# A change to a kernel

A Trainium2 kernel in raw Bass. Each change is traced through the code before it is run; then its result is given, and at the end why.

## The inputs

From the reference program:

~~~python
D_MODEL = 1024
BATCH = 1
SEQ = 256
DEPTH = 2
D_MIX = D_MODEL
DN_HEADS = 4
DN_HEAD_DIM = 128
DN_WIDTH = DN_HEADS * DN_HEAD_DIM
DN_CONV = 4
CHUNK = 64
SC_WIDTH = D_MIX - DN_WIDTH
SC_GROUPS = 4
SC_GROUP_DIM = SC_WIDTH // SC_GROUPS
SC_CONV = 3
D_FF = ((8 * D_MODEL + 3 * 256 - 1) // (3 * 256)) * 256
W_IN_COLS = 4 * DN_WIDTH + 2 * DN_HEADS + 3 * SC_WIDTH
EPS = 1e-6
GRID_W = 64
CTX_LEN = 256
HEAD_DIM = 128
N_HEADS = D_MODEL // HEAD_DIM
N_KV_HEADS = N_HEADS // 4
Q_GROUP = N_HEADS // N_KV_HEADS
Q_BLOCK = 128
ATTN_SCALE = HEAD_DIM ** -0.5
ROPE_THETA = 10000.0
ROPE_PAIRS = HEAD_DIM // 4
CONV_WIDTH = 31
CONV_CH = D_MODEL
POOL_WINDOWS = (2, 4, 8, 16)
POOL_GROUPS = len(POOL_WINDOWS)
POOL_CH = D_MODEL
POOL_GROUP_CH = POOL_CH // POOL_GROUPS
N_BRANCH = 3
D_FF_2 = 2816
FFN_CONV_WIDTH = 3
N_MOD = 6
ATTN_W = N_HEADS * HEAD_DIM
KV_W = N_KV_HEADS * HEAD_DIM
Q_END = ATTN_W
K_END = Q_END + KV_W
V_END = K_END + KV_W
CONV_END = V_END + 2 * CONV_CH
def setup_inputs(seed=0):
    out = dict(first_inputs(seed))
    for name, value in second_inputs(seed + 1).items():
        if name != "x":
            out[name + "_2"] = value
    return out
def setup_inputs(seed=0):
    import zlib
    import numpy as np
    out = dict(_drawn_inputs(seed))
    spreads = {}
    factors = {'dn_norm_g': 5.152,
     'sc_norm_g': 3.256,
     'norm2_g': 3.066,
     'final_norm_g': 2.856,
     'ctx_2': 8.0,
     'c_ctx_2': 4.547,
     'b_ada_2': 5.207,
     'b_in_2': 8.0,
     'q_gain_2': 8.0,
     'k_gain_2': 8.0,
     'conv_dw_b_2': 8.0,
     'conv_ln_g_2': 61.652,
     'conv_ln_b_2': 64.0,
     'conv_pw_b_2': 45.429,
     'pool_scale_2': 7.33,
     'b_out_2': 32.426,
     'ffn_dw_b_2': 23.899}
    for name, (base, spread) in spreads.items():
        noise = np.random.default_rng([zlib.crc32(name.encode()), seed]).standard_normal(out[name].shape)
        drawn = base * np.exp(spread * noise) if base else spread * noise
        out[name] = jnp.asarray(drawn.astype(out[name].dtype))
    for name, factor in factors.items():
        out[name] = (out[name] * factor).astype(out[name].dtype)
    return out
~~~

## The kernel

This version passes the check below. Parts that the changes do not touch are left out, as marked.

~~~python
from contextlib import ExitStack
import concourse.bass as bass
from concourse import mybir
import numpy as np
F32 = mybir.dt.float32
ALU = mybir.AluOpType
ACT = mybir.ActivationFunctionType
AX = mybir.AxisListType
P = 128
D = 1024
KD = D // P
SEQ = 256
CTX = 256
TOK = SEQ + CTX
DEPTH = 2
EPS = 1e-6
LN_EPS = 1e-5
HEADS = 4
CONV = 4
SC_CONV = 3
D_FF = 2816
KF = D_FF // P
W_IN_COLS = 3592
B_AT, SC_AT = 2048, 2056
NE = 2 * HEADS
N_HEADS, KV_HEADS = 8, 2
CW = 31
CPAD = CW // 2
POOLS = (2, 4, 8, 16)
PPAD = max(POOLS) // 2
D_IN = 7680
Q_AT, CONV_AT, GATE_AT, POOL_AT, MIX_AT = 0, 1536, 2560, 3584, 4608
ATTN_SCALE = P ** -0.5
ALPHA = (2 * DEPTH) ** 0.25
GRID_W = 64
ROPE_THETA = 10000.0
N_MOD = 6
PC = 256
SLOTS = 6
BANKS = 4
N_ADA = N_MOD * D // PC
ADA_BANKS = 3
KPARTS = ((0, 8), (8, 8), (16, 6))
P1_BA, P1_QKV, P1_Z, P1_GC, P1_HV, P1_GB, P1_ADA, P1_OUT, P1_FFN, P1_DOWN, P1_ALL = (
    0, 2, 8, 10, 12, 14, 16, 40, 44, 66, 78)
C1_QKV, C1_Z, C1_GC, C1_HV, C1_GB, C1_OUT, C1_FFN, C1_DOWN, C1_ALL = 0, 12, 16, 20, 24, 28, 36, 80, 88
P2_CONV, P2_QKV, P2_POOL, P2_G0, P2_PMIX, P2_G2, P2_PW, P2_G1, P2_OUT, P2_FFN, P2_DOWN, P2_ALL = (
    0, 8, 14, 18, 22, 26, 30, 34, 38, 42, 64, 76)
C2_CONV, C2_QKV, C2_POOL, C2_G0, C2_PMIX, C2_G2, C2_PW, C2_G1, C2_OUT, C2_FFN, C2_DOWN, C2_ALL = (
    0, 16, 28, 36, 44, 52, 60, 68, 76, 84, 128, 136)
P2_AT, C2_AT = DEPTH * P1_ALL, DEPTH * C1_ALL
assert P1_ALL % SLOTS == 0 and C1_ALL % BANKS == 0 and C2_ALL % BANKS == 0
N1_IN, N1_L2, N1_MIX, N1_FFN, N1_ALL = 0, 1, 2, 3, 4
N_FINAL = DEPTH * N1_ALL
V1 = {}
for _name, _n in (("norm1", 8), ("dnw", 48), ("scw", 12), ("dng", 1), ("scg", 4), ("norm2", 8),
                  ("alog", 4), ("dtb", 4), ("ada", 48)):
    V1[_name] = sum(n for _, n in V1.values()), _n
V1_N = sum(n for _, n in V1.values())
V2 = {}
for _name, _n in (("bin", 60), ("qg", 1), ("kg", 1), ("cw", CW * KD), ("cb", 8), ("clg", 8),
                  ("clb", 8), ("pwb", 8), ("psc", 8), ("bout", 8), ("l1g", 8), ("l1b", 8), ("l2g", 8),
                  ("l2b", 8), ("fw", 3 * KF), ("fb", KF)):
    V2[_name] = sum(n for _, n in V2.values()), _n
V2_N = sum(n for _, n in V2.values())
LEVELS = 7
TAB = {}
for _name, _n in (("ident", P), ("upper", P), ("cap", P), ("level", LEVELS * P), ("perm", P), ("cos", SEQ),
                  ("sin", SEQ), ("cnt", len(POOLS) * SEQ), ("one", 1), ("inv_d", 1), ("inv_p", 1), ("eps", 1),
                  ("ln_eps", 1)):
    TAB[_name] = sum(n for _, n in TAB.values()), _n
TAB_N = sum(n for _, n in TAB.values())
def tables():
    m, c = np.meshgrid(np.arange(P), np.arange(P), indexing="ij")
    t = np.arange(SEQ)
    out = {"ident": (m == c), "upper": (m <= c), "cap": np.where(m <= c, 0.0, -3e38)}
    out["level"] = np.concatenate(
        [(m // (2 << s) == c // (2 << s)) & (m % (2 << s) < (1 << s)) & (c % (2 << s) >= (1 << s))
         for s in range(LEVELS)], axis=1)
    half = (c // 32) % 2
    out["perm"] = np.where((half == 0) & (m == c + 32), -1.0, 0.0) + np.where((half == 1) & (m == c - 32), 1.0, 0.0)
    pairs = P // 4
    inv = np.float32(ROPE_THETA) ** (-np.arange(pairs, dtype=np.float32) / np.float32(pairs))
    row, col = (t // GRID_W).astype(np.float32), (t % GRID_W).astype(np.float32)
    ang = np.stack([np.outer(inv, row), np.outer(inv, col)]).astype(np.float32)
    ang = np.repeat(ang[:, None], 2, axis=1).reshape(P, SEQ)
    out["cos"], out["sin"] = np.cos(ang), np.sin(ang)
    cnt = np.stack([np.clip(t - w // 2 + w, 0, SEQ) - np.clip(t - w // 2, 0, SEQ) for w in POOLS])
    out["cnt"] = np.broadcast_to((1.0 / cnt).reshape(1, -1), (P, len(POOLS) * SEQ))
    for name, v in (("one", 1.0), ("inv_d", 1.0 / D), ("inv_p", 1.0 / P), ("eps", EPS), ("ln_eps", LN_EPS)):
        out[name] = np.full((P, 1), v)
    return np.concatenate([out[n].astype(np.float32) for n in TAB], axis=1)
class Order:
    def __init__(self, eng, sem):
        self.eng, self.sem, self.base, self.n, self.outer = eng, sem, 0, 0, []
    def __call__(self, ins):
        self.n += 1
        ins.then_inc(self.sem, 1)
    def wait(self):
        self.eng.wait_ge(self.sem, self.base + self.n)
    def enter(self, i, steps, first=0):
        self.outer.append((self.base, self.n, steps))
        self.base = i * steps + (self.base - first * steps)
    def leave(self, turns):
        base, n, steps = self.outer.pop()
        assert self.n - n == steps, ("steps of a turn", self.n - n, steps)
        self.base, self.n = base, n + steps * turns
def flat(v):
    return v.rearrange("p a b -> p (a b)")
def build(nc, x, ctx_in, cond, vec1, vec_final, vec2, tabs, w_in, w_out, w_gate, w_up, w_down,
          w_ada, w_in2, w_pool, w_pw, w_out2, w_up2, w_down2, out):
    with ExitStack() as ctx:
        def sb(name, cols):
            return ctx.enter_context(nc.sbuf_tensor(name, [P, cols], F32))
        def sem(name):
            return ctx.enter_context(nc.semaphore(name))
        W = sb("W", SLOTS * KD * PC)[:, :].rearrange("p (s k n) -> p s k n", s=SLOTS, k=KD)
        X = sb("X", KD * TOK)[:, :].rearrange("p (k t) -> p k t", k=KD)
        Hn = sb("Hn", KD * TOK)[:, :].rearrange("p (k t) -> p k t", k=KD)
# ... lines 120 to 127 left out
        ARENA = 28100
        arena = sb("arena", ARENA)
        ps = ctx.enter_context(nc.psum_tensor("ps", [P, 8, 512], F32))
        at = [0]
        def take(*dims):
            n = int(np.prod(dims))
            v = arena[:, at[0]:at[0] + n]
            at[0] += n
            assert at[0] <= ARENA, at[0]
            if len(dims) == 2:
                v = v.rearrange("p (a b) -> p a b", b=dims[1])
            if len(dims) == 3:
                v = v.rearrange("p (a b c) -> p a b c", b=dims[1], c=dims[2])
            return v
        def T(name, i=0, n=None):
            a, m = TAB[name]
            return tab[:, a + i:a + i + (n or m)]
        def v1(name, i=0, n=1):
            return p1[:, V1[name][0] + i:V1[name][0] + i + n]
        def v2(L, name, i=0, n=1):
            return p2[:, bass.ds(L * V2_N + V2[name][0] + i, n)]
        ident = T("ident")
        def ada_rows(jj):
            return xpad[0:2, jj % 12, CONV - 1:]
# ... lines 152 to 155 left out
        DT = take(NE, P)
        AT = take(NE, P)
# ... lines 158 to 168 left out
        M = take(NE, P)
        MT = take(NE, P)
        Y = take(NE, P)
# ... lines 172 to 192 left out
        GATES = 3
# ... lines 194 to 207 left out
        vec1_loaded, ctx_loaded = sem("vec1_loaded"), sem("ctx_loaded")
        panel_loaded = [sem(f"panel_loaded{s}") for s in range(SLOTS)]
        panels_done = sem("panels_done")
        drained = [sem(f"drained{b}") for b in range(BANKS)]
        act_order, dve_order, pool_order = sem("act_order"), sem("dve_order"), sem("pool_order")
        squares_ready, sums_ready, root_ready, scale_ready, spread_ready = (
# ... lines 214 to 227 left out
        def done(l, j):
            return l * P1_ALL + (SLOTS + j + 1)
        def out_of(l, c):
            return l * (C1_ALL // BANKS) + (c // BANKS + 2)
        def done2(L, j):
            return P2_AT + L * P2_ALL + SLOTS + j + 1
        def out_of2(L, c):
            return (C2_AT + L * C2_ALL + c) // BANKS + 2
        def rows(w, k0=0, n=KD):
            return w.rearrange("(k p) n -> p k n", p=P)[:, k0:k0 + n, :]
# ... lines 238 to 244 left out
        def width(L):
            return TOK if L == 0 else SEQ
        def streams(v, L):
            return v.rearrange("p (s t) -> p s t", t=SEQ)
        def mod(L, m, k, s):
            a = ((L * N_MOD + m) * KD + k) * 2 + s
            return mods[:, a:a + 1]
        def qk_tiles(L):
            return [(c, t) for c in range(10) for t in range(width(L) // P if c < N_HEADS else TOK // P)]
        def items(L):
            return [(h, t, 0 if t < 2 else SEQ, TOK if t < 2 else CTX) for h in range(N_HEADS) for t in range(width(L) // P)]
        def items_before(L):
            return sum(len(items(n)) for n in range(L))
        O_BANKS = (3, 7)
# ... lines 259 to 267 left out
                def put(j, src):
                    load(at_ + j, at_ + j, src)
                def four(j, first):
                    for n in range(4):
                        put(j + n, wi[:, :, first + n * PC:first + (n + 1) * PC])
# ... lines 273 to 300 left out
        def pool_second(pool):
# ... lines 302 to 304 left out
            for L in range(DEPTH):
                S = width(L) // SEQ
                pool.wait_ge(drained[3], out_of2(L, -1))
                for buf, pad in ((cbuf, CPAD), (pbuf, PPAD)):
                    for a in (0, pad + SEQ):
# ... lines 310 to 312 left out
                for c in range(KD):
                    g = c // 2
                    pool.wait_ge(drained[c % BANKS], out_of2(L, C2_POOL + c))
                    w, size = pbuf[:, c, 0:S, :], 1
                    for n in range(g + 1):
# ... lines 318 to 327 left out
        def act_second(act, order, squares, root):
            def chunk(L, j, c, n):
                act.wait_ge(panels_done, done2(L, j))
                return ps[:, c % BANKS, 0:n]
            for L in range(DEPTH):
                n_tok = width(L)
                S = n_tok // SEQ
                for j in range(4):
                    for c in range(2):
                        src = chunk(L, P2_CONV + 2 * j + 1, 2 + c, n_tok)
                        if j:
                            act.wait_ge(drained[c], out_of2(L, C2_CONV + 4 * (j - 1) + c))
                        act.activation(sg[:, c, 0:n_tok], src, ACT.Sigmoid, bias=v2(L, "bin", 20 + 2 * j + c)).then_inc(drained[2 + c], 1)
                for c in range(12):
                    n = n_tok if c < N_HEADS else TOK
                    dst = qk[:, c, 0:n] if c < 10 else vT[:, c - 10, 0:n]
                    act.activation(dst, chunk(L, P2_QKV + c // 2, c, n), ACT.Identity, bias=v2(L, "bin", c)).then_inc(drained[c % BANKS], 1)
                act.wait_ge(drained[1], out_of2(L, C2_QKV + 9))
                squares(pooled[:, :, 0:n_tok], qk[:, 0:N_HEADS, 0:n_tok])
                squares(ksq, qk[:, N_HEADS:10, :])
                act.wait_ge(pads_ready, 4 * L + 4)
                for c in range(KD):
                    src = streams(chunk(L, P2_POOL + c // 2, c, n_tok), L)
                    act.activation(pbuf[:, c, 0:S, PPAD:PPAD + SEQ], src, ACT.Identity, bias=v2(L, "bin", 28 + c)).then_inc(drained[c % BANKS], 1)
                act.wait_ge(v_turned, L + 1)
                act.activation(flat(vt2), flat(ps[:, 4:6, :]), ACT.Copy).then_inc(v_ready, 1)
                root([SUM2 + S_ALL * L + S_QK], len(qk_tiles(L)))
                todo, a0 = items(L), items_before(L)
                def exp(i):
                    act.wait_ge(max_ready, a0 + i + 1)
                    if i >= 2:
                        act.wait_ge(turn_mm, a0 + i - 1)
                    n = todo[i][3]
                    act.activation(prob[:, i % 2, 0:n], ps[:, 4 + i % 2, 0:n], ACT.Exp, bias=stat[:, 1, i % 4:i % 4 + 1], scale=ATTN_SCALE,
                                   accum_out=stat[:, 2, i % 4:i % 4 + 1]).then_inc(exp_ready, 1)
                def output(i):
                    h, t, _, _ = todo[i]
                    act.wait_ge(o_mm, a0 + i + 1)
                    act.activation(qk[:, h, t * P:(t + 1) * P], ps[:, O_BANKS[i % 2], 0:P], ACT.Copy).then_inc(attn_ready, 1)
# ... lines 367 to 378 left out
                def gates(j, c0, first, nth):
                    for c in range(KD):
                        src = chunk(L, j + c // 2, c0 + c, n_tok)
                        g = 24 * L + KD * nth + c
                        if g >= GATES:
                            act.wait_ge(gated, g - GATES + 1)
                        act.activation(sg[:, g % GATES, 0:n_tok], src, ACT.Sigmoid, bias=v2(L, "bin", first + c)).then_inc(drained[c % BANKS], 1)
                gates(P2_G0, C2_G0, 36, 0)
                for c in range(KD):
                    src = streams(chunk(L, P2_PMIX + c // 2, c, n_tok), L)
                    act.activation(pbuf[:, c, 0:S, PPAD:PPAD + SEQ], src, ACT.Copy, scale=v2(L, "psc", c)).then_inc(drained[c % BANKS], 1)
                gates(P2_G2, C2_G2, 52, 1)
                def variance(nth, s_at, src):
                    act.wait_ge(centred, 3 * L + nth + 1)
                    for k in range(2):
                        squares(pooled[:, 4 * k:4 * k + 4, 0:n_tok], src[:, 4 * k:4 * k + 4, 0:n_tok])
                    root([SUM2 + S_ALL * L + s_at + 1], n_tok // P, "ln_eps")
# ... lines 396 to 399 left out
                for c in range(KD):
                    src = streams(chunk(L, P2_PW + c // 2, c, n_tok), L)
                    act.activation(cbuf[:, c, 0:S, CPAD:CPAD + SEQ], src, ACT.Identity, bias=v2(L, "pwb", c)).then_inc(drained[c % BANKS], 1)
                gates(P2_G1, C2_G1, 44, 2)
                variance(1, S_LN1, X)
# ... lines 405 to 413 left out
        def dve_second(dve, order, invert):
            def chunk(L, j, c, n):
                dve.wait_ge(panels_done, done2(L, j))
                return ps[:, c % BANKS, 0:n]
            dve.sem_inc(aconv_ready, 2)
            for L in range(DEPTH):
                n_tok = width(L)
                S = n_tok // SEQ
# ... lines 422 to 434 left out
                def modulate(n_streams, m):
                    for k in range(KD):
                        for s in range(n_streams):
                            ins = dve.tensor_scalar(Hn[:, k, lo_(s):hi_(s)], X[:, k, lo_(s):hi_(s)], mod(L, m + 1, k, s), mod(L, m, k, s),
                                                    ALU.mult, ALU.add)
                    ins.then_inc(h2_ready, 1)
# ... lines 441 to 445 left out
                for j in range(4):
                    for c in range(2):
                        dve.wait_ge(drained[2 + c], out_of2(L, C2_CONV + 4 * j + 2 + c))
                        k = 2 * j + c
                        dve.scalar_tensor_tensor(out=cbuf[:, k, 0:S, CPAD:CPAD + SEQ], in0=streams(ps[:, c, 0:n_tok], L), scalar=v2(L, "bin", 12 + k),
                                                 in1=streams(sg[:, c, 0:n_tok], L), op0=ALU.add, op1=ALU.mult).then_inc(drained[c], 1)
                dve.wait_ge(drained[1], out_of2(L, C2_CONV + 13))
                dve.wait_ge(pads_ready, 4 * L + 4)
                def depthwise(first, end):
# ... lines 455 to 483 left out
                def maximum(i):
                    s, n = i % 4, todo[i][3]
                    dve.wait_ge(score_mm, a0 + i + 1)
                    order(dve.tensor_reduce(stat[:, 0, s:s + 1], ps[:, 4 + i % 2, 0:n], AX.X, ALU.max))
                    order.wait()
                    dve.tensor_scalar(stat[:, 1, s:s + 1], stat[:, 0, s:s + 1], -ATTN_SCALE, None, ALU.mult).then_inc(max_ready, 1)
# ... lines 490 to 499 left out
                for c in range(KD):
                    g = 24 * L + c
                    dve.wait_ge(drained[c % BANKS], out_of2(L, C2_G0 + c))
                    dve.tensor_tensor(qk[:, c, 0:n_tok], qk[:, c, 0:n_tok], sg[:, g % GATES, 0:n_tok], ALU.mult).then_inc(gated, 1)
                def add_branch(nth, c0, branch):
                    for c in range(KD):
                        g = 24 * L + KD * nth + c
                        dve.wait_ge(drained[c % BANKS], out_of2(L, c0 + c))
                        v = streams(sg[:, g % GATES, 0:n_tok], L)
                        order(dve.tensor_tensor(v, v, branch(c), ALU.mult))
                        order.wait()
                        if g >= KD:
                            dve.wait_ge(gated, g - KD + 1)
                        dve.tensor_tensor(qk[:, c, 0:n_tok], qk[:, c, 0:n_tok], sg[:, g % GATES, 0:n_tok], ALU.add).then_inc(gated, 1)
                depthwise(3, 4)
                dve.drain().then_inc(dw_ready, 1)
                add_branch(1, C2_G2, lambda c: pbuf[:, c, 0:S, PPAD:PPAD + SEQ])
                def centre(nth, s_at, sp_at, src):
                    dve.wait_ge(sums_ready, SUM2 + S_ALL * L + s_at + 1)
                    dve.tensor_copy(scales[:, 0:tiles], ps[:, 7, 0:tiles]).then_inc(scale_ready, 1)
                    dve.wait_ge(spread_ready, SP2 + SP_ALL * L + sp_at + 1)
                    for k in range(KD):
                        ins = dve.tensor_tensor(src[:, k, 0:n_tok], src[:, k, 0:n_tok], ps[:, 4, 0:n_tok], ALU.subtract)
                    ins.then_inc(centred, 1)
                    dve.wait_ge(centred, 3 * L + nth + 1)
                    invert([SUM2 + R_ALL * L + R_CONV + nth], tiles)
                    dve.wait_ge(spread_ready, SP2 + SP_ALL * L + sp_at + 2)
                def layer_norm(nth, s_at, sp_at, gain, bias):
                    centre(nth, s_at, sp_at, X)
                    for k in range(KD):
                        order(dve.tensor_tensor(X[:, k, 0:n_tok], X[:, k, 0:n_tok], ps[:, 5, 0:n_tok], ALU.mult))
                    order.wait()
                    for k in range(KD):
                        order(dve.tensor_scalar(X[:, k, 0:n_tok], X[:, k, 0:n_tok], v2(L, gain, k), v2(L, bias, k), ALU.mult, ALU.add))
                    order.wait()
                def add_gated(j, step, c0, m):
                    for c in range(KD):
                        v = chunk(L, j + c // 2 * step, c0 + c, n_tok)
                        for s in range(S):
                            ins = dve.scalar_tensor_tensor(out=X[:, c, lo_(s):hi_(s)], in0=v[:, lo_(s):hi_(s)], scalar=mod(L, m, c, s),
                                                           in1=X[:, c, lo_(s):hi_(s)], op0=ALU.mult, op1=ALU.add)
                        ins.then_inc(drained[c % BANKS], 1)
                    dve.wait_ge(drained[3], out_of2(L, c0 + 7))
                centre(0, S_CONV, 10, co)
                for k in range(KD):
                    ins = dve.tensor_tensor(co[:, k, 0:n_tok], co[:, k, 0:n_tok], ps[:, 5, 0:n_tok], ALU.mult)
                ins.then_inc(lnorm_ready, 1)
                add_branch(2, C2_G1, lambda c: cbuf[:, c, 0:S, CPAD:CPAD + SEQ])
                add_gated(P2_OUT, 1, C2_OUT, 2)
                layer_norm(1, S_LN1, 12, "l1g", "l1b")
                modulate(S, 3)
                order(dve.memset(abuf[:, :, :, 0:1], 0.0))
                order(dve.memset(abuf[:, :, :, 1 + SEQ:2 + SEQ], 0.0))
                dve.wait_ge(h2_ready, 2 * L + 2)
                order(dve.tensor_scalar(X[:, :, 0:n_tok], X[:, :, 0:n_tok], ALPHA, None, ALU.mult))
                order.wait()
                with dve.Fori(0, KF // 2) as i:
                    order.enter(i, 4)
                    for j in range(3):
                        for c in range(2):
                            src, acc = abuf[:, c, 0:S, j:j + SEQ], streams(sg[:, c, 0:n_tok], L)
                            w = v2(L, "fw", 2 * i + (j * KF + c))
                            if j == 0:
                                dve.wait_ge(drained[c], i + out_of2(L, C2_FFN + c))
                                dve.wait_ge(drained[2 + c], i + out_of2(L, C2_FFN - BANKS + 2 + c))
                                order(dve.tensor_scalar(acc, src, w, v2(L, "fb", 2 * i + c), ALU.mult, ALU.add))
                            else:
                                ins = dve.scalar_tensor_tensor(out=acc, in0=src, scalar=w, in1=acc, op0=ALU.mult, op1=ALU.add)
                                if j == 1:
                                    order(ins)
                                else:
                                    ins.then_inc(aconv_ready, 1)
                        if j < 2:
                            order.wait()
                    for c in range(2):
                        dve.wait_ge(asilu_ready, 2 * i + (2 * (KF // 2) * L + c + 1))
                        dve.wait_ge(panels_done, 2 * i + done2(L, P2_FFN + 1))
                        dve.tensor_tensor(flat(hid2[:, bass.ds(2 * i + c, 1), 0:n_tok]), sg[:, c, 0:n_tok], ps[:, 2 + c, 0:n_tok],
                                          ALU.mult).then_inc(drained[2 + c], 1)
                    order.leave(KF // 2)
                add_gated(P2_DOWN + 2, 3, C2_DOWN, 5)
                layer_norm(2, S_LN2, 14, "l2g", "l2b")
                dve.drain().then_inc(x2_ready, 1)
        def pe_second(pe, sums, spread, panel):
            for L in range(DEPTH):
                n_tok = width(L)
                tiles = n_tok // P
                a_p = P2_AT + L * P2_ALL
                def panel2(j, c, rhs, n=n_tok, turn=0, turn_c=0, **more):
                    panel(a_p + j, turn * 16 + 16 * ((a_p + j) // SLOTS + 1), [turn_c + out_of2(L, c + m - BANKS) for m in range(2)], c,
                          lambda k: rhs[:, k, 0:n], n, **more)
                def four(j, c, rhs):
                    for m in range(4):
                        panel2(j + m, c + 2 * m, rhs)
                def sums2(s_at, src, n=tiles):
                    sums([[src[:, k, t * P:(t + 1) * P] for k in range(KD)] for t in range(n)], T("inv_d"))
                def layer_norm(s_at, src, squares_at):
                    sums2(s_at, src)
                    pe.wait_ge(scale_ready, SUM2 + S_ALL * L + s_at + 1)
                    spread(4, 0, tiles)
                    pe.wait_ge(squares_ready, SQ2 + SQ_ALL * L + squares_at)
                    sums2(s_at + 1, pooled)
                    pe.wait_ge(scale_ready, SUM2 + S_ALL * L + s_at + 2)
                    spread(5, 0, tiles)
                pe.wait_ge(h2_ready, 2 * L + 1)
                for j in range(8):
                    panel2(P2_CONV + j, C2_CONV + 2 * j, Hn)
                for j in range(6):
                    panel2(P2_QKV + j, C2_QKV + 2 * j, Hn, n_tok if j < 4 else TOK)
                four(P2_POOL, C2_POOL, Hn)
                pe.wait_ge(drained[3], out_of2(L, C2_QKV + 11))
                for t in range(4):
                    for v in range(KV_HEADS):
                        e = KV_HEADS * t + v
                        last = pe.transpose(ps[:, 4 + e // 4, e % 4 * P:(e % 4 + 1) * P], vT[:, v, t * P:(t + 1) * P], ident)
                last.then_inc(v_turned, 1)
                pe.wait_ge(squares_ready, SQ2 + SQ_ALL * L + 2)
                cells = qk_tiles(L)
                sums([[(pooled[:, c, :] if c < N_HEADS else ksq[:, c - N_HEADS, :])[:, t * P:(t + 1) * P]] for c, t in cells], T("inv_p"))
                pe.wait_ge(scale_ready, SUM2 + S_ALL * L + S_QK + 1)
                pe.wait_ge(v_ready, L + 1)
                def norm_spread(c):
                    spread(4 + c % 3, cells.index((c, 0)), sum(m == c for m, _ in cells))
                for c in range(3):
                    norm_spread(c)
                for c in range(10):
                    pe.wait_ge(rotated, 10 * L + c + 1)
                    pe.matmul(ps[:, 4 + c % 3, 0:SEQ], T("perm"), qk[:, c, 0:SEQ], start=True, stop=True).then_inc(perm_ready, 1)
                    if c + 3 < 10:
                        pe.wait_ge(rope_done, 10 * L + c + 1)
                        norm_spread(c + 3)
                pe.wait_ge(rope_done, 10 * L + 10)
                pe.wait_ge(drained[3], out_of2(L, C2_POOL + 7))
                todo, a0 = items(L), items_before(L)
                def score(i):
                    h, t, k0, n = todo[i]
                    if i >= 2:
                        pe.wait_ge(exp_ready, a0 + i - 1)
                    pe.matmul(ps[:, 4 + i % 2, 0:n], qk[:, h, t * P:(t + 1) * P], qk[:, N_HEADS + h // (N_HEADS // KV_HEADS), k0:k0 + n],
                              start=True, stop=True).then_inc(score_mm, 1)
                score(0)
                score(1)
                for i, (h, t, k0, n) in enumerate(todo):
                    kv = h // (N_HEADS // KV_HEADS)
                    pe.wait_ge(prob_ready, a0 + i + 1)
                    if i:
                        pe.wait_ge(probT_ready, a0 + i)
                    for m in range(n // P):
                        last = pe.transpose(ps[:, 6, m * P:(m + 1) * P], prob[:, i % 2, m * P:(m + 1) * P], ident)
                    last.then_inc(turn_mm, 1)
                    if i + 2 < len(todo):
                        score(i + 2)
                    pe.wait_ge(probT_ready, a0 + i + 1)
                    if i >= 2:
                        pe.wait_ge(attn_ready, a0 + i - 1)
                    for m in range(n // P):
                        last = pe.matmul(ps[:, O_BANKS[i % 2], 0:P], vt2[:, k0 // P + m, kv * P:(kv + 1) * P], probT[:, i % 2, m * P:(m + 1) * P],
                                         start=(m == 0), stop=(m == n // P - 1))
                    last.then_inc(o_mm, 1)
                pe.wait_ge(attn_ready, a0 + len(todo))
                four(P2_G0, C2_G0, Hn)
                pe.wait_ge(pooled_ready, KD * (L + 1))
                for j in range(4):
                    panel2(P2_PMIX + j, C2_PMIX + 2 * j, pooled[:, 2 * j:2 * j + 2, :], part=(0, 2), k_all=2)
                four(P2_G2, C2_G2, Hn)
                pe.wait_ge(dw_ready, L + 1)
                layer_norm(S_CONV, co, 4)
                pe.wait_ge(lsilu_ready, KD * (L + 1))
                four(P2_PW, C2_PW, co)
                four(P2_G1, C2_G1, Hn)
                pe.wait_ge(gated, 24 * (L + 1))
                four(P2_OUT, C2_OUT, qk)
                pe.wait_ge(drained[3], out_of2(L, C2_OUT + 7))
                layer_norm(S_LN1, X, 6)
                with pe.Fori(0, 3) as i:
                    pe.wait_ge(h2_ready, 2 * L + 2)
                    for j in range(6):
                        panel2(P2_FFN + j, C2_FFN + 2 * j, Hn, turn=i, turn_c=3 * i)
                for j in range(18, 22):
                    panel2(P2_FFN + j, C2_FFN + 2 * j, Hn)
                with pe.Fori(0, 2) as i:
                    pe.wait_ge(drained[3], out_of2(L, C2_FFN + 43))
                    for j in range(6):
                        panel2(P2_DOWN + j, C2_DOWN + j // 3 * 2, hid2, turn=i, turn_c=i, part=KPARTS[j % 3], k_all=KF)
                pe.wait_ge(drained[3], out_of2(L, C2_DOWN + 7))
                layer_norm(S_LN2, X, 8)
        @block.sync
        def _(sp):
            sp.dma_start(X1, x).then_inc(loaded, 16)
            sp.dma_start(tab[:, :], tabs).then_inc(loaded, 16)
            sp.sem_inc(panels_done, SLOTS)
            for b in range(BANKS):
                sp.sem_inc(drained[b], 1)
            def load(panel, j, src, waited=False):
                s = j % SLOTS
                if not waited:
                    sp.wait_ge(panels_done, panel + 1)
                sp.dma_start(W[:, s, 0:src.shape[1], 0:src.shape[2]], src).then_inc(panel_loaded[s], 16)
            with sp.Fori(0, DEPTH) as l:
# ... lines 699 to 730 left out
        def _(pool):
# ... lines 732 to 734 left out
            with pool.Fori(0, DEPTH) as l:
                pool.wait_ge(drained[3], out_of(l, -1))
                pool.dma_start(p1[:, :], vec1[l]).then_inc(vec1_loaded, 16)
                pool.wait_ge(at_ready, l + 1)
# ... lines 739 to 746 left out
        def _(act):
            order = Order(act, act_order)
            act.wait_ge(loaded, 32)
            def squares(dst, src):
                act.activation(dst, src, ACT.Square).then_inc(squares_ready, 1)
            def root(nth, n, eps="eps"):
                act.wait_ge(sums_ready, nth[0] + 1)
                act.activation(roots[:, 0:n], ps[:, 7, 0:n], ACT.Sqrt, bias=T(eps)).then_inc(root_ready, 1)
            def evacuate(l, j, c, dst, func=ACT.Copy):
                act.wait_ge(panels_done, done(l, j))
                act.activation(dst, ps[:, c % BANKS, 0:SEQ], func).then_inc(drained[c % BANKS], 1)
            def ada(l, jj):
                act.wait_ge(panels_done, done(l, P1_ADA + jj))
                if jj >= 12:
                    act.wait_ge(ada_turned, N_ADA * l + (jj - 11))
                act.activation(ada_rows(jj), ps[0:2, jj % ADA_BANKS, 0:PC], ACT.Copy).then_inc(ada_out, 1)
            act.wait_ge(cond_loaded, 16)
            act.activation(cnd, cnd, ACT.Silu).then_inc(cond_ready, 1)
            with act.Fori(0, DEPTH) as l:
                order.enter(l, 5)
                norm = l * N1_ALL
                act.wait_ge(drained[3], out_of(l, -1))
                for k in range(2):
                    squares(sq1[:, 4 * k:4 * k + 4, :], X1[:, 4 * k:4 * k + 4, :])
# ... lines 771 to 831 left out
                root([norm + N1_MIX], 16)
                act.wait_ge(drained[3], out_of(l, C1_OUT + 7))
                for k in range(2):
                    squares(sq1[:, 4 * k:4 * k + 4, :], X1[:, 4 * k:4 * k + 4, :])
                root([norm + N1_FFN], 2)
                with act.Fori(0, KF // 2) as i:
                    for c in range(2):
                        act.wait_ge(panels_done, done(l, P1_FFN) + 2 * i)
                        act.wait_ge(drained[2 + c], out_of(l, C1_FFN - BANKS + 2 + c) + i)
                        act.activation(gs1[:, c, :], ps[:, c, 0:SEQ], ACT.Silu).then_inc(drained[c], 1)
                order.leave(DEPTH)
            act.wait_ge(drained[3], out_of(DEPTH - 1, C1_DOWN + 7))
            for k in range(2):
                squares(sq1[:, 4 * k:4 * k + 4, :], X1[:, 4 * k:4 * k + 4, :])
# ... lines 846 to 849 left out
        def _(dve):
            order = Order(dve, dve_order)
            def invert(nth, n):
                dve.wait_ge(root_ready, nth[0] + 1)
                dve.reciprocal(scales[:, 0:n], roots[:, 0:n]).then_inc(scale_ready, 1)
            def chunk(l, j, c):
                dve.wait_ge(panels_done, done(l, j))
                return ps[:, c % BANKS, 0:SEQ]
            def normalise(norm, spreads, gain, dst):
                invert([norm], 2)
                dve.wait_ge(spread_ready, spreads)
                for k in range(KD):
                    dve.scalar_tensor_tensor(out=dst[:, k, :], in0=X1[:, k, :], scalar=gain(k), in1=ps[:, 4, 0:SEQ],
                                             op0=ALU.mult, op1=ALU.mult).then_inc(h_ready, 1)
            def tiles(v):
                return v.rearrange("p (n h) -> p n h", n=2)
# ... lines 866 to 868 left out
            with dve.Fori(0, DEPTH) as l:
# ... lines 870 to 884 left out
                for c0 in range(0, 12, 2):
                    for j in range(CONV):
                        for c in range(c0, c0 + 2):
                            w = v1("dnw", j * 12 + c)
                            src = xpad[:, c, j:j + SEQ]
                            if j == 0:
                                dve.wait_ge(drained[c % BANKS], out_of(l, C1_QKV + c))
                                order(dve.tensor_scalar(qkv[:, c, :], src, w, None, ALU.mult))
                            else:
# ... lines 894 to 907 left out
                for c in range(4):
                    dve.wait_ge(drained[c], out_of(l, C1_GC + c))
                    dve.tensor_tensor(spad[:, c, SC_CONV - 1:], chunk(l, P1_HV + c // 2, C1_HV + c), gc[:, c, :], ALU.mult).then_inc(drained[c], 1)
                dve.wait_ge(turned, 2 * l + 2)
# ... lines 912 to 929 left out
                dve.tensor_tensor(flat(qkT), flat(ps[:, 6:8, :]), flat(DT), ALU.mult)
                dve.wait_ge(drained[3], out_of(l, C1_HV + 3))
                for j in range(SC_CONV):
                    for c in range(4):
# ... lines 934 to 941 left out
                for c in range(4):
                    dve.wait_ge(drained[c], out_of(l, C1_GB + c))
                    dve.tensor_tensor(ysc[:, c, :], ysc[:, c, :], gb[:, c, :], ALU.mult).then_inc(y_ready, 1)
                dve.wait_ge(blocks_ready, l * LEVELS + 1)
# ... lines 946 to 953 left out
                for h in range(HEADS):
                    order(dve.tensor_scalar(kbg[:, h, :], ktok[:, HEADS + h, :], bge[:, HEADS + h:HEADS + h + 1], None, ALU.mult))
                    order(dve.tensor_scalar(kdec[:, h, :], ktok[:, h, :], DT[:, h, P - 1:P], None, ALU.mult))
                dve.tensor_tensor(qdec, qdec, qkv[:, 0:HEADS, P:SEQ], ALU.mult).then_inc(keys_ready, 1)
                for s in range(1, LEVELS):
                    dve.wait_ge(inv_mm, l * (2 * LEVELS - 1) + (2 * s + 1))
                    if s < LEVELS - 1:
                        if s == 1:
                            dve.wait_ge(inv_turned, l + 1)
                        else:
                            dve.wait_ge(inv_m, l * LEVELS + s)
                        dve.tensor_tensor(flat(M), flat(M), flat(ps[:, 6:8, :]), ALU.subtract)
                    dve.tensor_tensor(flat(MT), flat(MT), flat(ps[:, 4:6, :]), ALU.subtract).then_inc(inv_m, 1)
                invert([norm + N1_MIX], 16)
                dve.wait_ge(ada_turned, N_ADA * l + N_ADA)
                dve.tensor_tensor(mods[:, bass.ds(l * (N_MOD * KD * 2), N_MOD * KD * 2)].rearrange("p (k c) -> p k c", c=2),
                                  ps[:, 3, 0:N_MOD * KD * 2].rearrange("p (k c) -> p k c", c=2),
                                  v1("ada", 0, N_MOD * KD).unsqueeze(2).to_broadcast([P, N_MOD * KD, 2]),
                                  ALU.add).then_inc(mods_ready, 1)
                for i in range(2):
                    dve.wait_ge(spread_ready, l * 6 + 4 + i)
                    for h in range(HEADS):
                        ins = dve.scalar_tensor_tensor(out=mix1[:, 4 * i + h, :], in0=(odn, ysc)[i][:, h, :],
                                                       scalar=v1("dng") if i == 0 else v1("scg", h),
                                                       in1=ps[:, 4 + 2 * i + h // 2, h % 2 * SEQ:(h % 2 + 1) * SEQ],
                                                       op0=ALU.mult, op1=ALU.mult)
                        order(ins)
                order.wait()
                dve.wait_ge(drained[3], out_of(l, C1_Z + 3))
                dve.tensor_tensor(mix1[:, 0:4, :], mix1[:, 0:4, :], zs, ALU.mult).then_inc(mix_ready, 1)
                for c in range(KD):
                    v = chunk(l, P1_OUT + c // 2, C1_OUT + c)
                    dve.tensor_tensor(X1[:, c, :], X1[:, c, :], v, ALU.add).then_inc(drained[c % BANKS], 1)
                normalise(norm + N1_FFN, l * 6 + 6, lambda k: v1("norm2", k), H1)
                with dve.Fori(0, KF // 2) as i:
                    for c in range(2):
                        dve.wait_ge(drained[c], out_of(l, C1_FFN + c) + i)
                        dve.wait_ge(panels_done, done(l, P1_FFN + 1) + 2 * i)
                        dve.tensor_tensor(hid1[:, bass.ds(2 * i + c, 1), :].rearrange("p a t -> p (a t)"), gs1[:, c, :],
                                          ps[:, 2 + c, 0:SEQ], ALU.mult).then_inc(drained[2 + c], 1)
                for c in range(KD):
                    v = chunk(l, P1_DOWN + 2 + c // 2 * 3, C1_DOWN + c)
                    dve.tensor_tensor(X1[:, c, :], X1[:, c, :], v, ALU.add).then_inc(drained[c % BANKS], 1)
                order.leave(DEPTH)
            dve.wait_ge(vec2_loaded, 32)
            normalise(N_FINAL, 6 * DEPTH + 1, lambda k: pf[:, k:k + 1], X1)
            dve_second(dve, order, invert)
        @block.tensor
        def _(pe):
            def sums(lhs, weight):
                for i, parts in enumerate(lhs):
                    for n, part in enumerate(parts):
                        last = pe.matmul(ps[:, 7, i:i + 1], part, weight, start=(n == 0), stop=(n == len(parts) - 1))
                last.then_inc(sums_ready, 1)
            def spread(bank, first, n):
                for i in range(n):
                    last = pe.matmul(ps[:, bank + i // 4, i % 4 * P:(i % 4 + 1) * P],
                                     scales[:, first + i:first + i + 1].to_broadcast([P, P]), ident, start=True, stop=True)
                last.then_inc(spread_ready, 1)
            def norm_of_x(norm, squared):
                pe.wait_ge(squares_ready, squared)
                sums([[sq1[:, k, t * P:(t + 1) * P] for k in range(KD)] for t in range(2)], T("inv_d"))
                pe.wait_ge(scale_ready, norm + 1)
                spread(4, 0, 2)
            def panel(j, loads, frees, c, rhs, n_tok, part=(0, KD), k_all=KD):
                s = j % SLOTS
                k0, kn = part
                pe.wait_ge(panel_loaded[s], loads)
                for n in range(2):
                    b = (c + n) % BANKS
                    if k0 == 0:
                        pe.wait_ge(drained[b], frees[n])
                    for k in range(kn):
                        last = pe.matmul(ps[:, b, 0:n_tok], W[:, s, k, n * P:(n + 1) * P], rhs(k0 + k),
                                         start=(k0 + k == 0), stop=(k0 + k == k_all - 1))
                last.then_inc(panels_done, 1)
            def loads1(l, j):
                return l * (16 * P1_ALL // SLOTS) + 16 * (j // SLOTS + 1)
            def panel1(l, j, c, rhs, turn=0, **more):
                turn_c = more.pop("turn_c", 0)
                panel(j, loads1(l, j) + 16 * turn, [out_of(l, c + n - BANKS) + turn_c for n in range(2)], c,
                      lambda k: rhs[:, k, 0:SEQ], SEQ, **more)
            def problems(bank, lhs, rhs):
                for e in range(NE):
                    last = pe.matmul(ps[:, bank + e // 4, e % 4 * P:(e % 4 + 1) * P], lhs(e), rhs(e), start=True, stop=True)
                return last
            def heads(bank, *products):
                for h in range(HEADS):
                    for n, (lhs, rhs) in enumerate(products):
                        last = pe.matmul(ps[:, bank, h * P:(h + 1) * P], lhs(h), rhs(h), start=(n == 0), stop=(n == len(products) - 1))
                return last
            def ada_columns(l, jj):
                for n in range(2):
                    c = 2 * (2 * jj + n)
                    last = pe.matmul(ps[:, 3, c:c + 2], ada_rows(jj)[:, n * P:(n + 1) * P], ident[0:2, 0:2], start=True, stop=True)
                last.then_inc(ada_turned, 1)
            def ada(l, jj):
                j = P1_ADA + jj
                s = j % SLOTS
                pe.wait_ge(panel_loaded[s], loads1(l, j))
                if jj >= ADA_BANKS:
                    pe.wait_ge(ada_out, N_ADA * l + (jj - ADA_BANKS + 1))
                    ada_columns(l, jj - ADA_BANKS)
                for k in range(KD):
                    last = pe.matmul(ps[0:2, jj % ADA_BANKS, 0:PC], cnd[:, k, :], W[:, s, k, :], start=(k == 0), stop=(k == KD - 1))
                last.then_inc(panels_done, 1)
            def tile_of(v, first):
                return lambda e: v[:, first + e % HEADS, e // HEADS * P:(e // HEADS + 1) * P]
            pe.wait_ge(loaded, 32)
            pe.wait_ge(cond_ready, 1)
            with pe.Fori(0, DEPTH) as l:
                norm = l * N1_ALL
                norm_of_x(norm + N1_IN, 8 * l + 2)
                pe.wait_ge(h_ready, 16 * l + 8)
                for j in range(2):
                    pe.wait_ge(panel_loaded[P1_BA + j], loads1(l, P1_BA + j))
                    for k in range(KD // 2):
                        last = pe.matmul(ps[0:NE, 5, 0:SEQ], W[:, P1_BA + j, k, 0:NE], H1[:, KD // 2 * j + k, :],
                                         start=(j == 0 and k == 0), stop=(j == 1 and k == KD // 2 - 1))
                    last.then_inc(panels_done, 1)
                for j in range(2):
                    panel1(l, P1_QKV + j, C1_QKV + 2 * j, H1)
                pe.wait_ge(ba_out, l + 1)
                for t in range(2):
                    last = pe.matmul(ps[:, 6, NE * t:NE * (t + 1)], ba_rows[:, t * P:(t + 1) * P], ident[0:NE, 0:NE], start=True, stop=True)
                last.then_inc(ba_turned, 1)
                for j in range(2, 8):
                    panel1(l, P1_QKV + j, C1_QKV + 2 * j, H1)
                pe.wait_ge(squares_ready, 8 * l + 4)
                sums([[sq1[:, c, t * P:(t + 1) * P]] for c in range(8) for t in range(2)], T("one"))
                for j in range(2):
                    panel1(l, P1_GC + j, C1_GC + 2 * j, H1)
                pe.wait_ge(scale_ready, norm + (N1_L2 + 1))
                spread(4, 0, 8)
                spread(6, 8, 8)
                for j in range(2):
                    panel1(l, P1_HV + j, C1_HV + 2 * j, H1)
                pe.wait_ge(qk_ready, 2 * l + 2)
                pe.wait_ge(silu_ready, 12 * l + 12)
                for bank, first in ((4, HEADS), (6, 2 * HEADS)):
                    src = tile_of(qkv, first)
                    for e in range(NE):
                        last = pe.transpose(ps[:, bank + e // 4, e % 4 * P:(e % 4 + 1) * P], src(e), ident)
                    last.then_inc(turned, 1)
                for j in range(2):
                    panel1(l, P1_GB + j, C1_GB + 2 * j, H1)
                pe.wait_ge(g_ready, l + 1)
                pe.wait_ge(vtok_ready, l + 1)
                pe.matmul(ps[:, 6, 0:NE], T("upper"), glog, start=True, stop=True).then_inc(cum_ready, 1)
                pe.wait_ge(ktok_ready, l + 1)
                problems(4, lambda e: glog[:, e:e + 1].to_broadcast([P, P]), lambda e: T("upper")).then_inc(cum_ready, 1)
                for b in range(BANKS):
                    pe.wait_ge(drained[b], out_of(l, C1_GB + b))
                for jj in range(2):
                    ada(l, jj)
                pe.wait_ge(diff_ready, l + 1)
                problems(6, tile_of(qkv, HEADS), tile_of(qkv, HEADS)).then_inc(kk_ready, 1)
                ada(l, 2)
                pe.wait_ge(exps_ready, l + 1)
                problems(4, lambda e: beta[:, e:e + 1].to_broadcast([P, P]), lambda e: ident).then_inc(kk_ready, 1)
                ada(l, 3)
# ... lines 1115 to 1123 left out
                for s in range(1, LEVELS):
                    B = Bt[:, s % 2, :].rearrange("p (e c) -> p e c", e=NE)
# ... lines 1126 to 1168 left out
                with pe.Fori(0, 3) as i:
                    pe.wait_ge(h_ready, 16 * l + 16)
                    for j in range(6):
                        panel1(l, P1_FFN + j, C1_FFN + 2 * j, H1, turn=i, turn_c=3 * i)
                for j in range(18, 22):
                    panel1(l, P1_FFN + j, C1_FFN + 2 * j, H1)
                with pe.Fori(0, 2) as i:
                    pe.wait_ge(drained[3], out_of(l, C1_FFN + 43))
                    for j in range(6):
                        panel1(l, P1_DOWN + j, C1_DOWN + j // 3 * 2, hid1, turn=i, turn_c=i, part=KPARTS[j % 3], k_all=KF)
            norm_of_x(N_FINAL, 8 * DEPTH + 2)
            pe_second(pe, sums, spread, panel)
def kernel(**inputs):
    import concourse.bacc as bacc
    from concourse.bass_utils import run_bass_kernel_spmd
    a = {n: np.asarray(v) for n, v in inputs.items()}
    def columns(v):
        return np.ascontiguousarray(v.reshape(-1, P).T)
    def layers(pack):
        return np.stack([np.concatenate(pack(l), axis=1) for l in range(DEPTH)])
    def every(v):
        return np.broadcast_to(v[None, :], (P, v.shape[0]))
    def tokens(v):
        return np.ascontiguousarray(v[0].reshape(-1, KD, P).transpose(2, 1, 0))
# ... lines 1193 to 1206 left out
    args = {n: nc.dram_tensor(n, v.shape, F32, kind="ExternalInput").ap() for n, v in arrays.items()}
    out = nc.dram_tensor("out", (P, KD, SEQ), F32, kind="ExternalOutput").ap()
# ... lines 1209 to 1212 left out
~~~

## The check

Each version is built for the chip and then run in the instruction-level simulator with its race detector on. The run must end, and the outputs must be finite and agree with the reference within bounds. A version can fail by a data race, a semaphore race, a deadlock, NaN or inf, wrong values, a read of memory that it has not written, or a refusal by the build. The simulator fills memory that was never written with NaN and refuses most reads of bytes that still belong to an earlier tile.

## Change 1, to the kernel above

~~~diff
--- before.py
+++ after.py
@@ -36,7 +36,7 @@
 ROPE_THETA = 10000.0
 N_MOD = 6
 PC = 256
-SLOTS = 6
+SLOTS = 3
 BANKS = 4
 N_ADA = N_MOD * D // PC
 ADA_BANKS = 3
@@ -586,7 +586,7 @@
                 tiles = n_tok // P
                 a_p = P2_AT + L * P2_ALL
                 def panel2(j, c, rhs, n=n_tok, turn=0, turn_c=0, **more):
-                    panel(a_p + j, turn * 16 + 16 * ((a_p + j) // SLOTS + 1), [turn_c + out_of2(L, c + m - BANKS) for m in range(2)], c,
+                    panel(a_p + j, turn * (16 * (6 // SLOTS)) + 16 * ((a_p + j) // SLOTS + 1), [turn_c + out_of2(L, c + m - BANKS) for m in range(2)], c,
                           lambda k: rhs[:, k, 0:n], n, **more)
                 def four(j, c, rhs):
                     for m in range(4):
@@ -1031,7 +1031,7 @@
                 return l * (16 * P1_ALL // SLOTS) + 16 * (j // SLOTS + 1)
             def panel1(l, j, c, rhs, turn=0, **more):
                 turn_c = more.pop("turn_c", 0)
-                panel(j, loads1(l, j) + 16 * turn, [out_of(l, c + n - BANKS) + turn_c for n in range(2)], c,
+                panel(j, loads1(l, j) + 16 * (6 // SLOTS) * turn, [out_of(l, c + n - BANKS) + turn_c for n in range(2)], c,
                       lambda k: rhs[:, k, 0:SEQ], SEQ, **more)
             def problems(bank, lhs, rhs):
                 for e in range(NE):
~~~

### Trace

1. Hunks in order.
 - `SLOTS = 3` alters the slot dimension of W, the number of `panel_loaded` semaphores, the initial `sp.sem_inc(panels_done, SLOTS)`, `done`, `done2`, every `j % SLOTS` and `j // SLOTS`.
 - In `panel2` the wait per turn becomes `turn * (16 * (6 // SLOTS))` = 32 per turn.
 - In `panel1` the same step becomes `16 * (6 // SLOTS) * turn` = 32 per turn.

2. Build-time facts. `assert P1_ALL % SLOTS == 0` gives 78 % 3 = 0. W shrinks from 6·8·256·4 = 49152 to 24576 bytes per partition, so space only eases. Slots named directly are `W[:, P1_BA + j, ...]` and `panel_loaded[P1_BA + j]` for j = 0, 1; both lie below 3.

3. Does the refill wait still protect a slot? `load` waits `panels_done >= panel + 1`, and the semaphore starts at 3. Panel 0 needs 1, panel 2 needs 3: all three start at once. Panel 3 goes to slot 0 and needs 4, so panel 0 must be finished. Panel 77 goes to slot 2 and needs 78 = 3 + 75, so panels 0 to 74 are finished, and 74 % 3 = 2 is the previous tenant. The increment sits on the last matmul of a panel (`last.then_inc(panels_done, 1)`); the Trainium skill's TensorE page says matmuls start and complete in program order, so it covers all the reads of that slot.

4. Do consumers of the products count alike? `done(l, j)` = 78l + 3 + j + 1. For l = 0, j = 2 that is 6 = 3 + 3 panels, which is panel 2 finished. `done2(0, 0)` = 156 + 4 = 160 = 3 + 157. The seed and the offset move together, so the readers on ACT and DVE see the same event as before.

5. Straight-line load counts. `loads1` = l·(16·78 // 3) + 16·(j // 3 + 1) = 416l + ... . For l = 1, j = 0 it is 432: each slot has 26 loads from layer 0, plus one. For j = 77 in layer 0 it is 16·26 = 416, the last load of slot 2. Ada calls `loads1(l, j)` with `j % SLOTS`, for example j = 16: slot 1, 16·6 = 96, panels 1, 4, 7, 10, 13, 16, six loads.

6. First-stage loops. FFN panels are 44 + 6i + j. For j = 0: slot 2, i = 0 wants 16·15 = 240; panels 2, 5, ..., 44 number 15. For i = 1 the panel is 50, whose rank is 17, so 272 = 240 + 32. For i = 2 it is 56, rank 19, 304 = 240 + 64. The slot repeats because 6 % 3 = 0. The straight tail begins at 62: 16·21 = 336, panels 2 to 62 by threes number 21. Down starts at 66, slot 0: 368, then panel 72: 400 = 368 + 32.

7. Second stage, where P2_ALL = 76 is not a multiple of 3. `panel` receives the absolute `a_p + j`. For L = 0, a_p = 156: slot 0, 16·53 = 848, after 52 loads per slot in stage one. For L = 1, a_p = 232: slot 1, 16·78; panels 1, 4, ..., 232 number 78. FFN at L = 1 starts at 274, slot 1, 16·92; turn 1 is 280, 16·94, a step of 32. Down starts at 296, slot 2, 16·99; its second turn, 302, gives 16·101. All agree. The printed loader `put` calls `load(at_ + j, at_ + j, src)`, so its slots are absolute as well.

8. Can one semaphore have two loads in flight? The Trainium skill's DMA page warns that a shared semaphore can be filled by a later DMA. Load j + 3 is issued only after panel j finished, which itself waited for load j; hence at most one per slot.

9. Could shorter prefetch close a cycle? SP waits for PE through `panels_done`; PE waits for loads in the same index order: BA, QKV and Z, GC, HV, GB, ADA, OUT, FFN, DOWN, then stage two in order. With panel j pending on PE, SP needs only panels up to j − 3 for its load. Thus no circle on these two semaphores. BA's two panels use slots 0 and 1, both free at once.

10. The body of the SP loop, most of `load_second` and the uses of `waited=True` are left out; a group wait spanning more than three panels there would matter, but nothing printed shows one. The bank waits through `drained` do not contain SLOTS.

11. Weighing: the riskiest access is the load refilling a slot after three panels instead of six, closed by `sp.wait_ge(panels_done, panel + 1)` with the seed of SLOTS; the loop counts are closed by the 32 per turn. The forecast is a pass, with the unseen loader lines as the remaining doubt.

Verdict before the run: it passes the check (chance of passing: 87 in 100).

### Result

The version passed the check.

## Why change 1 passed

A near version failed with a data race:

~~~text
RaceCondition: Single-core race (core 0)
READ(W) without proper synchronization with prior op WRITE(W) that updates panel_loaded2 to 272, but this READ only waited on panel_loaded2 >= 256. The prior op is SDMA packets on HWDGE queue of SP (qSPDynamicHW) engines 0,1,2,3,4,5,6,7,8,9,10,11,12,13,14,15 (#52 on engine 0).
[cut]
~~~

From that version to this one:

~~~diff
--- before.py
+++ after.py
@@ -587,5 +587,5 @@
                 a_p = P2_AT + L * P2_ALL
                 def panel2(j, c, rhs, n=n_tok, turn=0, turn_c=0, **more):
-                    panel(a_p + j, turn * 16 + 16 * ((a_p + j) // SLOTS + 1), [turn_c + out_of2(L, c + m - BANKS) for m in range(2)], c,
+                    panel(a_p + j, turn * (16 * (6 // SLOTS)) + 16 * ((a_p + j) // SLOTS + 1), [turn_c + out_of2(L, c + m - BANKS) for m in range(2)], c,
                           lambda k: rhs[:, k, 0:n], n, **more)
                 def four(j, c, rhs):
@@ -1032,5 +1032,5 @@
             def panel1(l, j, c, rhs, turn=0, **more):
                 turn_c = more.pop("turn_c", 0)
-                panel(j, loads1(l, j) + 16 * turn, [out_of(l, c + n - BANKS) + turn_c for n in range(2)], c,
+                panel(j, loads1(l, j) + 16 * (6 // SLOTS) * turn, [out_of(l, c + n - BANKS) + turn_c for n in range(2)], c,
                       lambda k: rhs[:, k, 0:SEQ], SEQ, **more)
             def problems(bank, lhs, rhs):
~~~

It holds because each wait on a slot's load semaphore still counts every load of that slot. The easiest place to break was the rolled loop `with pe.Fori(0, 3) as i:`, where six panels pass per turn. With six slots each slot gains one load per turn (16), with three slots two (32). The line `loads1(l, j) + 16 * (6 // SLOTS) * turn` supplies 32.

The near version kept `16 * turn`. The message fits the first panel of the second turn in the first layer: panel 50, 50 % 3 = 2, load number 17, so 272 is needed; the old line gives 240 + 16 = 256. That 256 proves only panel 47's load, the slot's previous tenant. The message does not name the panel, but both numbers and the semaphore match it. `panel2` had the same short step; at L = 0 panel 204 would wait for 1088 where 1104 is needed (not run).

The rule comes from the code and the message: the waited value must equal 16 times the number of loads of that slot. Refilling is safe through `sp.wait_ge(panels_done, panel + 1)`, with the seed `sp.sem_inc(panels_done, SLOTS)` moving with `done` and `done2`.

The trace in hindsight. The forecast was right. Step 6 decided it: 240, 272 and 304 recount correctly for panels 44, 50 and 56, and the near run's 256 against 272 is what the 32-per-turn step prevents. Steps 3, 4, 5 and 7 also recount: 78 = 3 + 75, 160 = 3 + 157, 416 and 432, and 16·92, 16·94, 16·99, 16·101. 

Step 7's absolute slot numbers for the second-stage loader rest on `at_`, whose definition is left out, and step 10 left the `waited=True` groups open. The pass shows that neither faults under the checker; it settles nothing about the chip.

To carry over. When the number of rotating buffer slots changes, recount every per-turn step of a slot's load semaphore in rolled loops as loads per slot per turn times 16, and check that it equals the straight-line count for the same panel.
